# A change to a kernel

A Trainium2 kernel in Tile. Each change is traced through the code before it is run; then its result is given, and at the end why.

## The inputs

From the reference program:

~~~python
D_MODEL = 1024
BATCH = 1
SEQ = 2048
DEPTH = 1
HEAD_DIM = 64
N_HEADS = D_MODEL // HEAD_DIM
N_SB_HEADS = N_HEADS // 2
N_CA_HEADS = N_HEADS - N_SB_HEADS
D_SB = N_SB_HEADS * HEAD_DIM
D_CA = N_CA_HEADS * HEAD_DIM
D_IN = 3 * D_SB + 3 * D_CA
D_FF = 4 * D_MODEL
CHUNK = 64
LEFT_CHUNKS = 8
BAND = (LEFT_CHUNKS + 1) * CHUNK
REL_CLIP = 128
N_REL = 2 * REL_CLIP + 1
Q_BLOCK = 128
EPS = 1e-6
NEG_INF = -1e30
kernel_name = "hybrid_stickbreak_chunkrel_adaln_encoder"
_drawn_inputs = setup_inputs
def setup_inputs(seed: int = 0) -> dict:
    key = jax.random.key(seed)
    ks = jax.random.split(key, 16)
    f32 = jnp.float32
    x = jax.random.normal(ks[0], (BATCH, SEQ, D_MODEL), f32)
    c = jax.random.normal(ks[1], (BATCH, D_MODEL), f32)
    g_norm1 = 1.0 + 0.01 * jax.random.normal(ks[2], (DEPTH, D_MODEL), f32)
    w_in = jax.random.normal(ks[3], (DEPTH, D_MODEL, D_IN), f32) * D_MODEL ** -0.5
    g_q = 1.0 + 0.01 * jax.random.normal(ks[4], (DEPTH, HEAD_DIM), f32)
    g_k = 1.0 + 0.01 * jax.random.normal(ks[5], (DEPTH, HEAD_DIM), f32)
    rel_bias = 0.1 * jax.random.normal(ks[6], (DEPTH, N_CA_HEADS, N_REL), f32)
    w_o = jax.random.normal(ks[7], (DEPTH, D_MODEL, D_MODEL), f32) * D_MODEL ** -0.5
    g_norm2 = 1.0 + 0.01 * jax.random.normal(ks[8], (DEPTH, D_MODEL), f32)
    w1 = jax.random.normal(ks[9], (DEPTH, D_MODEL, D_FF), f32) * D_MODEL ** -0.5
    w2 = jax.random.normal(ks[10], (DEPTH, D_FF, D_MODEL), f32) * D_FF ** -0.5
    w_ada = jax.random.normal(ks[11], (DEPTH, D_MODEL, 6 * D_MODEL), f32) * (0.5 * D_MODEL ** -0.5)
    b_ada = 0.01 * jax.random.normal(ks[12], (DEPTH, 6 * D_MODEL), f32)
    return {"x": x, "c": c, "g_norm1": g_norm1, "w_in": w_in, "g_q": g_q, "g_k": g_k,
            "rel_bias": rel_bias, "w_o": w_o, "g_norm2": g_norm2, "w1": w1, "w2": w2,
            "w_ada": w_ada, "b_ada": b_ada}
def setup_inputs(seed=0):
    import zlib
    import numpy as np
    out = dict(_drawn_inputs(seed))
    spreads = {}
    factors = {'g_norm1': 8.0, 'g_q': 8.0, 'g_k': 8.0, 'rel_bias': 8.0, 'g_norm2': 8.0, 'b_ada': 3.443}
    for name, (base, spread) in spreads.items():
        noise = np.random.default_rng([zlib.crc32(name.encode()), seed]).standard_normal(out[name].shape)
        drawn = base * np.exp(spread * noise) if base else spread * noise
        out[name] = __import__('jax').numpy.asarray(drawn.astype(out[name].dtype))
    for name, factor in factors.items():
        out[name] = (out[name] * factor).astype(out[name].dtype)
    return out
~~~

## The kernel

This version passes the check below. Parts that the changes do not touch are left out, as marked.

~~~python
from contextlib import ExitStack
from itertools import product
import concourse.bass as bass
import concourse.tile as tile
from concourse import mybir
from concourse.masks import make_identity
from concourse._compat import with_exitstack
F32 = mybir.dt.float32
F32R = mybir.dt.float32r
BF16 = mybir.dt.bfloat16
AF = mybir.ActivationFunctionType
ALU = mybir.AluOpType
# ... lines 13 to 24 left out
CW = 256
# ... lines 26 to 33 left out
class Banks:
    def __init__(self, *homes):
        self.homes = list(homes)
    def tile(self, shape, dtype, tag, name):
        pl, tag, bufs = self.homes.pop(0)
        self.homes.append((pl, tag, bufs))
        return pl.tile(shape, dtype, tag=tag, name=name, bufs=bufs)
class Later:
    def __init__(self):
        self.jobs = []
    def add(self, ticks, job):
        self.jobs.append([ticks, job])
# ... lines 46 to 52 left out
    def flush(self):
        while self.jobs:
            self.jobs.pop(0)[1]()
@with_exitstack
def encoder_kernel(ctx, tc, xs, c, g1, g2, w_in, w_first, w_rest, gqk, bias, w_o, w1, w2, w_ada, b_ada, out):
# ... lines 58 to 68 left out
    ring = ctx.enter_context(tc.tile_pool(name="ring", bufs=3))
    padr = ctx.enter_context(tc.tile_pool(name="padr", bufs=1, side="right"))
    padr.tile([P, 56], F32, tag="pad", name="padr")
    pz = ctx.enter_context(tc.tile_pool(name="pz", bufs=4, space=PSUM))
    zb, db = (pz, "z", 4), (pz, "ps", 2)
    dense = Banks(db)
    hx = ctx.enter_context(ExitStack())
    hxp = hx.enter_context(tc.tile_pool(name="hxp", bufs=KT))
    def scratch(name, shape, *counts):
        return {i: dram.tile(shape, F32, name=name + "_".join(map(str, i))) for i in product(*map(range, counts))}
# ... lines 79 to 105 left out
    def column(tag):
        small[tag].append(small[tag].pop(0))
# ... lines 108 to 168 left out
    def mm3(ps, st_hi, st_lo, mv_hi, mv_lo, first, last, more=False):
        pe.matmul(ps, st_hi, mv_hi, start=first, stop=False, skip_group_check=more)
# ... lines 171 to 181 left out
    def residual(g, n, ps, xr):
        dve.scalar_tensor_tensor(xr, ps, mod[:, 2 * KT + n : 2 * KT + n + 1], xr, op0=ALU.mult, op1=ALU.add)
        stores.append(lambda: sp.dma_start(scr_x[g, n], xr))
# ... lines 185 to 191 left out
    if True:
# ... lines 193 to 195 left out
        np_ = pa.enter_context(tc.tile_pool(name="np_", bufs=2))
# ... lines 197 to 220 left out
                raws[key, 0] = ring.tile([P, KT, CW], F32, tag="r8", name=f"wr{key[0]}_{p}")
                src = w_in[p]
            else:
                raws[key, m] = ring.tile([P, KT // 2, TB], F32, tag="r8", name=f"wr{key[0]}_{p}_{m}")
# ... lines 225 to 231 left out
        def weight_parts(key, m):
            f, p = key
            w = w_tile(f"{f}_{p}_{m}")
            wts.setdefault(key, []).append(w)
# ... lines 236 to 251 left out
        def pump():
            while coming and free[0]:
                weight_parts(*coming.pop(0))
        scales = []
        def scale_last():
            for x in scales:
                x[0] += 1
            while scales and scales[0][0] == 2:
                scales.pop(0)[1]()
        def stage(nm):
            return stp.tile([P, 2, TB], F32R, tag="st", name=f"st{nm}")
        def project(key, tb, ht, last):
# ... lines 264 to 284 left out
            for tt in range(4):
# ... lines 286 to 318 left out
                def scale(tt=tt, ps=ps, y=y):
                    q = stp.tile([P, TB], F32, tag="qh", name=f"qh{nm}_{tt}", bufs=6)
                    qh.append(q)
# ... lines 322 to 325 left out
                scales.append([0, scale])
# ... lines 327 to 335 left out
        def prepare_wo(n):
            raw = stp.tile([P, KT, P], F32, tag="bg", name=f"wo{n}", bufs=2)
            sp.dma_start(raw, w_o[n])
            def rest():
# ... lines 340 to 343 left out
            behind.add(4, rest)
        def prepare_bias(h):
            b = stp.tile([P, WIN], F32, tag="bg", name=f"b{h}", bufs=2)
            sp.dma_start(b, bias[h])
            def rest():
# ... lines 349 to 351 left out
            behind.add(4, rest)
# ... lines 353 to 359 left out
        def load_raws(*q):
            while loads and len(raws) - sum(len(wts.get(k, ())) >= (4 if k[1] < 4 else 4 * m + 4) for k, m in raws) < 3:
                load_raw(*loads.pop(0), *q)
# ... lines 363 to 371 left out
        def start_norm(tb, wait, more):
# ... lines 373 to 381 left out
            norms.add(wait, second)
# ... lines 383 to 393 left out
                return [hxp.tile([P, 2, TB], F32R, tag="hx", name=f"ht{tb}_{k}") for k in range(KT)]
# ... lines 395 to 409 left out
        first = (2, 0, 1)
        wraw, adas = [], {}
        def load_first(k):
            if k % 2 == 0:
                wraw.append(ring.tile([P, 2, 3, CW], F32, tag="r8", name=f"wf{k}"))
# ... lines 415 to 474 left out
        pss = [b.tile([P, TB], F32, tag="ps", name=f"pq{p}_3_{n}") for b, (p, n) in zip((pp, pp, pq) * 2, product(first, range(2)))]
# ... lines 476 to 486 left out
        for k in range(KT):
# ... lines 488 to 492 left out
            rest = norm_apply(0, xts[3][k], k, hts[3], np_, "a3") if k else None
            for j in ((KT + k + 1, k + 1) if k else (1,)) if k + 1 < KT else ():
                ada_column(j, adas[j])
                if rest:
                    rest = rest()
            if rest:
                rest()
# ... lines 500 to 508 left out
            if k == KT - 3:
                load_raw(*loads.pop(0), osp)
# ... lines 511 to 514 left out
            for m, p in enumerate(first):
# ... lines 516 to 523 left out
            for m, p in enumerate(first) if k < 2 else ():
# ... lines 525 to 530 left out
        for m, p in enumerate(first):
# ... lines 532 to 535 left out
        for i in range(NH):
            todo.insert(6 * i + 2, (1.8, lambda i=i: prepare_bias(i)))
            todo.insert(6 * i + 5, (4.4, lambda i=i: prepare_wo(i)))
# ... lines 539 to 563 left out
            if (job, n) == ((1, 6, 1), 3):
                end_norm(0, hts[0], KT // 2, KT)
            if (job, n) == ((1, 6, 0), 1):
                sp.dma_start(scr_h, whole[0].bitcast(F32))
        def run_job(n):
            nonlocal credit
            key, t = jobs[n][:2], jobs[n][2]
            last = n + 1 == len(jobs) or jobs[n + 1][:2] != key
            load_raws()
            if last and key != keys[-1]:
                after = keys[keys.index(key) + 1]
                coming.extend((after, m) for m in range(len(wts.get(after, ())), count[after]))
            bank = project(key, t, hts[t], last)
            for b in range(2 if key[1] < 4 else 4):
                hook(jobs[n], b)
                next(bank)
                behind.tick()
                norms.tick()
                later.tick()
                credit += (2.4 if key[0] else 1.65) if key[1] > 3 else 1.0 * key[0]
                while todo and credit > 0:
                    cost, job = todo.pop(0)
                    job()
                    credit -= cost
            for _ in bank:
                pass
            assert not coming
        for n in range(len(jobs) - 1):
            run_job(n)
        for _, job in todo:
            job()
        todo.clear()
        behind.flush()
        affine(1)
    er.close()
    ph = ctx.enter_context(ExitStack())
    if True:
        kp0 = ph.enter_context(tc.tile_pool(name="kp0", bufs=3, side="right"))
        zp = ph.enter_context(tc.tile_pool(name="zp", bufs=6, side="right"))
        zw = ph.enter_context(tc.tile_pool(name="zw", bufs=12, side="right"))
        ppo = ctx.enter_context(tc.tile_pool(name="ppo", bufs=2, space=PSUM))
        ab = (ppo, "acc", 2)
        ldq = osp
        sp = nc.sync
        def load_q(ca, h, g):
            q = kp0.tile([P, 2, TB], F32R, tag="q", name=f"q{ca}_{h}_{g}")
            r = (h % 2) * HD
            for dup in range(2):
                ldq.dma_start(q[dup * HD : (dup + 1) * HD, :, :].bitcast(F32), scr_q[ca, g, h // 2][r : r + HD])
            return q
        def load_k(ca, h, tb, n, nm):
            k = (kp1 if ca else kp0).tile([P, n * TB], F32R, tag=f"k{ca}", name=f"k{ca}_{h}_{nm}")
            r = (h % 2) * HD
            for i in range(n):
                for l in range(2):
                    ldq.dma_start(
                        k[l * HD : (l + 1) * HD, i * TB : (i + 1) * TB].bitcast(F32),
                        scr_k[ca, tb + i, h // 2][l, r : r + HD],
                    )
            return k
        def load_v(ca, h, tb, n, nm):
            v = (kp1 if ca else kp0).tile([P, n * TB // P, 2 * HD], F32R, tag=f"v{ca}", name=f"v{ca}_{h}_{nm}", bufs=3 if ca == 0 else 2)
            for i in range(n):
                ldq.dma_start(
                    v[:, i * 4 : i * 4 + 4].bitcast(F32),
                    scr_v[ca, tb + i, h // 4][h % 4],
                )
            return v
        def finish(u):
            r = (u.h % 2) * HD
            q = HD - r
            if u.h % 2 == 0:
                pend["o", u.g] = op.tile([P, TB], F32, tag="o", name=f"o{u.nm}")
            o = pend["o", u.g]
            tmp = op.tile([P, TB], F32, tag="otmp", name=f"otmp{u.nm}")
            rows = slice(r, r + HD)
            act.copy(tmp[rows, :], u.acc[q : q + HD, :])
            def rest():
                act.copy(o[rows, :], u.acc[rows, :])
                soon.append(add)
# ... lines 644 to 651 stand in the diff
            os = fp.tile([P, 2, TB], F32R, tag="st", name=f"os{u.nm}")
            split(os[:, 0, :], os[:, 1, :], o, pool)
            q = act if u is units[-1] else pool if u.ca and u.g == 0 else sp
            q.dma_start(scr_m[u.g, u.ca * 4 + u.h // 2], os.bitcast(F32))
            if u.ca and u.h == NH - 1 and u.g > 0:
                filler.append(Filler(outproj, u.g))
        pend = {}
        class Unit:
            def __init__(self, h, g, first, last):
                self.h, self.g, self.first, self.last = h, g, first, last
                self.nm = f"{self.ca}_{h}_{g}"
                self.ws = []
                self.wt = {}
            def transposes(self, j):
                kb, q0, q1 = self.blocks[j]
                nm = f"{self.nm}_{kb}"
                wt = pz.tile([P, TB], F32, tag="z", name=f"wt{nm}")
                for qi in range(q0, q1):
                    pe.transpose(wt[:, qi * P : (qi + 1) * P], self.weights(qi, kb), ident)
                self.wt[j] = wt
            def parts(self, j):
                kb, q0, q1 = self.blocks[j]
                nm = f"{self.nm}_{kb}"
                wt = self.wt[j]
                wh = wtp.tile([P, TB], F32R, tag="wth", name=f"wth{nm}")
                wl = wtp.tile([P, TB], F32R, tag="wtl", name=f"wtl{nm}")
                cols = slice(q0 * P, q1 * P)
                split(wh[:, cols], wl[:, cols], wt[:, cols])
                self.wt[j] = (wh, wl, cols, kb)
            def values(self, j):
                if j == 0 and self.first:
                    pend["acc"] = ppo.tile([P, TB], F32, tag="acc", name=f"acc{self.nm}")
                self.acc = pend["acc"]
                wh, wl, cols, kb = self.wt.pop(j)
                end = self.last and j == len(self.blocks) - 1
# ... lines 687 to 693 stand in the diff
                self.c = c
                super().__init__(h, g, c == g, c == NTB - 1)
                self.nm += f"_{c}"
                self.diag = c == g
                self.weight = 0.7 if self.diag else 1.0
                self.blocks = [(kb, 0, kb + 1 if self.diag else 4) for kb in (3, 2, 1, 0)]
            def load(self):
                if self.first:
                    pend["q"] = load_q(0, self.h, self.g)
                    pend["last"] = [None] * 4
                self.q = pend["q"]
                self.carry = pend["last"]
                self.k = self.shared("k", lambda: load_k(0, self.h, self.c, 1, f"{self.g}_{self.c}"))
            def load_values(self):
                self.v = self.shared("v", lambda: load_v(0, self.h, self.c, 1, f"{self.g}_{self.c}"))
            def shared(self, what, get):
                if self.g < 3:
                    pend[what] = get()
                return pend[what]
            def scores(self, qi):
                nm = f"{self.nm}_{qi}"
                c0 = qi * P if self.diag else 0
                n = TB - c0
                self.z = z = pz.tile([P, TB], F32, tag="z", name=f"z{nm}")
                qs = slice(qi * P, (qi + 1) * P)
                pe.matmul(z[:, :n], self.q[:, 0, qs], self.k[:, c0:], start=True, stop=False)
                pe.matmul(z[:, :n], self.q[:, 1, qs], self.k[:, c0:], start=False, stop=True)
            def soft1(self, qi):
                nm = f"{self.nm}_{qi}"
                c0 = qi * P if self.diag else 0
                n = TB - c0
                z = self.z
                w = zw.tile([P, TB], F32, tag="w", name=f"b{nm}")
                pt = zp.tile([P, TB + 1], F32, tag="p", name=f"p{nm}")
                act.activation(z[:, :n], z[:, :n], AF.Sigmoid, scale=-0.125)
                before = ones[:, 0:1] if self.diag else self.carry[qi]
                pool.tensor_copy(pt[:, 0:1], before)
                op, begin = (ALU.max, masked[:, :n]) if self.diag else (ALU.add, zero.to_broadcast([P, n]))
                dve.tensor_tensor_scan(
                    pt[:, 1 : n + 1], z[:, :n], begin, 1.0 if self.diag else before, op0=ALU.mult, op1=op,
                )
                pool.tensor_tensor(w[:, :n], pt[:, :n], pt[:, 1 : n + 1], op=ALU.subtract)
                self.carry[qi] = pt[:, n : n + 1]
                self.ws.append((w, c0))
            def soft2(self, qi):
                pass
            def weights(self, qi, kb):
                w, c0 = self.ws[qi]
                return w[:, kb * P - c0 : (kb + 1) * P - c0]
        class CA(Unit):
            ca = 1
            def __init__(self, h, g):
                super().__init__(h, g, True, True)
                self.weight = 0.9 * (1 if g < NTB - 1 else 0.75)
                self.nk = min(2 * TB, S - g * TB)
                self.tails = {}
                order = [3] + [kb for kb in (4, 2, 1, 0, 5, 6, 7) if kb < self.nk // P]
                self.blocks = [(kb, max(0, kb - 4), min(4, kb + 1)) for kb in order]
            def load(self):
                h, g, nk = self.h, self.g, self.nk
                self.q = load_q(1, h, g)
                if g == 3:
                    k, self.bt = pend["ca"]
                    self.k = k[:, TB:]
                    return
                self.k = load_k(1, h, g, nk // TB, f"{g}")
                self.bt = op.tile([P, WIN], F32, tag="bias", name=f"bias{h}_{g}", bufs=2)
                n = min(WIN, nk)
                sp.dma_start(self.bt[:, :n], scr_b[h,][:, :n])
                pend["ca"] = self.k, self.bt
            def load_values(self):
                if self.g == 3:
                    self.v = pend["cav"][:, TB // P :]
                    return
                self.v = pend["cav"] = load_v(1, self.h, self.g, self.nk // TB, f"{self.g}")
            def size(self, qi):
                n = min(WIN, self.nk - qi * P)
                return n, NEAR if n > TB else n
            def scores(self, qi):
                nm = f"{self.nm}_{qi}"
# ... lines 774 to 785 left out
            def tail(self, qi):
# ... lines 787 to 790 left out
                if n > hn:
                    m = column("m0")
                    t = self.tails.pop(qi)
                    dve.tensor_tensor_reduce(s[:, hn:n], t, self.bt[:, hn:n], -1.0, 3e38, ALU.add, ALU.min, m)
                self.sm[qi] = (s, m)
            def soft1(self, qi):
# ... lines 797 to 801 left out
                self.s, m = self.sm.pop(qi)
# ... lines 803 to 808 left out
            def soft2(self, qi):
# ... lines 810 to 815 left out
                self.ws.append(e)
# ... lines 817 to 819 left out
                first.append(scale)
            def weights(self, qi, kb):
                return self.ws[qi][:, (kb - qi) * P : (kb - qi + 1) * P]
        RESTS = {"wait": 1, "start": 0}
# ... lines 824 to 826 left out
        class Filler:
# ... lines 828 to 831 left out
            def fetch(self, n):
                while len(self.tiles) < n:
                    pl = (hx2, hxp, hxp)[turn[0] % 3]
                    turn[0] += 1
                    for k in range(len(self.tiles), len(self.tiles) + KT // 2):
                        t = pl.tile([P, 2, TB], F32R, tag="hx", name=f"fx{turn[0]}_{k}")
                        sp.dma_start(t.bitcast(F32), self.src(k))
                        self.tiles.append(t)
# ... lines 840 to 843 left out
            def load(self):
                if self.loaders:
                    self.ws.append(self.loaders.pop(0)())
            def first(self):
                while self.loaders:
# ... lines 849 to 854 left out
        def fill_qkv(self, tb, ht, pieces):
# ... lines 856 to 858 left out
                w = ring.tile([P, KT // 2, 2, CW], F32R, tag="r8", name=f"fw{tb}_{piece}_{i}")
# ... lines 860 to 863 left out
                    w = ring.tile([P, 2, 2, TB], F32R, tag="r8", name=f"fw{tb}_{piece}_{k}")
                else:
                    pl = (hx2, hxp, hxp)[turn[0] % 3]
                    w = pl.tile([P, 1, 2, TB], F32R, tag="hx", name=f"fv{tb}_{piece}_{k}")
# ... lines 868 to 879 left out
            for n, piece in enumerate(pieces[1:], 1):
# ... lines 881 to 887 left out
                for t, job in zip(times, loads(piece)):
                    plan.setdefault(t, []).append((n, job))
# ... lines 890 to 892 left out
            for got in self.first():
                parts[0].update(got)
            yield "wait" if tb == 0 else "start"
            for at, (n, j) in enumerate(banks):
# ... lines 897 to 901 left out
                for k in range(KT):
                    for m, job in plan.pop((at, k), ()):
# ... lines 904 to 913 left out
                def keep(piece=piece, j=j, ps=ps, nm=nm, last=last):
                    if piece not in wide:
                        st = fp.tile([P, 2, TB], F32R, tag="st", name=f"st{nm}")
                        act.copy(st[:, 0, :], ps)
                        halves = [(st[:, 0, :], st[:, 1, :], ps)]
                    else:
                        if j % 2 == 0:
                            svs[:] = [
                                fp.tile([P, NH // 2, 2, 2, HD], F32R, tag="st", name=f"sv{nm}_{hf}") for hf in range(2)
                            ]
                        halves = [
                            (
                                sv[:, :, j % 2, 0, :], sv[:, :, j % 2, 1, :],
                                ps[:, hf * CW : (hf + 1) * CW].rearrange("p (h d) -> p h d", d=HD),
                            )
                            for hf, sv in enumerate(svs)
                        ]
                        for hi, lo, half in halves:
                            act.copy(hi, half)
                    parts = list(svs)
                    def rest():
                        for hi, lo, half in halves:
                            dve.tensor_tensor(lo, half, hi.bitcast(F32), op=ALU.subtract)
                        if piece not in wide:
                            at = (0, tb, piece % 2 * 2 + j)
                            to = scr_k[at].rearrange("l d t -> d l t") if piece // 2 else scr_q[at]
                            sp.dma_start(to, st.bitcast(F32))
                        elif j % 2:
                            for hf, sv in enumerate(parts):
                                sp.dma_start(
                                    scr_v[piece // 6, tb, hf][:, :, j - 1 : j + 1, :].rearrange("h p t e -> p h (t e)"),
                                    sv.rearrange("p h t l d -> p h (t l d)").bitcast(F32),
                                )
                        if last:
                            have.add((piece, tb))
                    soon.append(rest)
                keep.bank = True
                yield keep
        def outproj(self, g):
            def load(n):
                w = ring.tile([P, 2, KT, P], F32R, tag="r8", name=f"ow{g}_{n}")
# ... lines 955 to 959 left out
            ws = self.first()
            rx = load_residual(g, 0, xrp)
            yield "wait"
            for n in range(KT):
                w, xr = ws.pop(0), rx
                if g == 1:
                    resident[n] = w
                if n + 2 < KT:
                    ws.append(load(n + 2))
# ... lines 969 to 980 left out
        def finish_row(g, n, ps, xr):
            residual(g, n, ps, xr)
            if g < 2 and drain:
                return
            stores.pop()()
            if g < 2:
                return
            def square():
                sq = rows[g] if n == 0 else op.tile([P, TB], F32, tag="otmp", name=f"sq{g}_{n}")
                act.activation(sq, xr, AF.Square)
                if n:
                    soon.append(lambda: add(sq))
            def add(sq):
                pool.tensor_tensor(rows[g], rows[g], sq, op=ALU.add)
                if n == KT - 1:
                    later.add(14 if g == 3 else 3, second)
            def second():
                pv = norm_columns(dense, rows[g], f"m{g}")
                def powers():
                    y = norm_powers(op, pv, f"m{g}")
                    later.add(2, lambda: spread(y))
                later.add(1, powers)
            def spread(y):
                dg = op.tile([P, TB], F32, tag="otmp", name=f"ndgm{g}").rearrange("p (a b) -> p a b", b=P)
                def part(i):
                    dve.tensor_tensor(
                        dg[:, i : i + 2], ident.unsqueeze(1).to_broadcast([P, 2, P]),
                        y[:, i : i + 2].unsqueeze(2).to_broadcast([P, 2, P]), op=ALU.mult,
                    )
                part(0)
                later.add(1, lambda: part(2))
                later.add(3, lambda: third(dg))
            def third(dg):
                pr = dense.tile([P, TB], F32, tag="ps", name=f"prm{g}")
                for i in range(4):
                    pe.matmul(pr[:, i * P : (i + 1) * P], ones, dg[:, i, :], start=True, stop=True)
                later.add(1, lambda: dve.tensor_copy(rows[g], pr))
            if n == 0:
                rows[g] = rp.tile([P, TB], F32, tag="r", name=f"r{g}")
            soon.append(square)
        LAG = 8
        STEPS = 4
        AVLAG = 3
        CAP = 5
        units = []
        for gs in ((2, 3), (1,), (0,)):
            units += [SB(h, g, c) for h in range(NH) for g in gs for c in range(g, NTB)]
            units += [CA(h, g) for h in range(NH) for g in gs]
        have = set()
        def step_shares(units, work):
            def pace(n):
                return 0.109 if n <= 2 * 128 - 20 else n * 0.000417 + 0.0135
            def vec(n):
                return n * 0.00105 + 0.08
            def scores(u, qi):
                if not u.ca:
                    n = TB - (qi * P if u.diag else 0)
                    return 2 * pace(n), n * 0.00227 + 0.1
                n, hn = u.size(qi)
                tail = n - hn
                return 2 * pace(hn) + (4 * pace(tail) if tail and qi < 2 else 0), n * 0.0013 + 0.5
            own, vector = [], []
            total = STEPS * len(units)
            for i in range(total + LAG):
                t = v = 0.0
                if i + 1 < total:
                    t += scores(units[(i + 1) // STEPS], (i + 1) % STEPS)[0]
                if i < total:
                    v += scores(units[i // STEPS], i % STEPS)[1]
                if i >= LAG:
                    u, st = units[(i - LAG) // STEPS], (i - LAG) % STEPS
                    nb = len(u.blocks)
                    for kb, q0, q1 in u.blocks[nb * st // STEPS : nb * (st + 1) // STEPS]:
                        t += (q1 - q0) * 0.109 + 2 * pace((q1 - q0) * P)
                        v += vec((q1 - q0) * P)
                own.append(t)
                vector.append(v)
            scale = (work * 0.227 + sum(own)) / sum(vector)
            return [max(0.15, scale * v - t) for v, t in zip(vector, own)]
        filler = [Filler(fill_qkv, 1, hts[1], (2, 3, 10, 0, 1)), Filler(fill_qkv, 0, None, (2, 3, 4, 10, 0, 1))]
        work = 14 * 48.0 + 5 * KT * KT * 3 / 2
        shares = step_shares(units, work)
        weight = sum(shares)
        credit = 0.0
        rest = 0
        late, soon, first, heavy = [], [], [], []
        def fill(part, more=0):
            nonlocal credit, rest, work, weight
            credit = min(credit, CAP) + part * (work - credit) / (weight * 0.95) + more
            weight -= part
            rest = max(0, rest - 1)
            while credit >= 1 and filler and not rest:
                got = next(filler[0].gen, None)
                if got is None:
                    filler.pop(0)
                elif got == "ahead":
                    for f in filler[1:2]:
                        f.ahead()
                elif callable(got):
                    soon.append(got)
                    rest = 1
                elif got in RESTS:
                    rest = RESTS[got]
                else:
                    credit -= got
                    work -= got
        def force(f):
            got = next(f.gen, None)
            if callable(got):
                got()
            return None if got is None else callable(got)
        def load(u):
            need = (10,) if u.ca else (2, 3, 0, 1) + ((4,) if u.g == 0 else ())
            if u.g < 2:
                while not all((p, u.g) in have for p in need):
                    while soon or heavy:
                        (heavy or soon).pop(0)()
                    force(filler[0])
            u.load()
        def value(u, j):
            u.values(j)
        VST = 2
        AHEAD = 2
        for u in units[:AHEAD]:
            load(u)
        for _ in range(2):
            filler[0].load()
        run_job(len(jobs) - 1)
        units[0].scores(0)
        later.flush()
        pa.close()
        hx2 = hx.enter_context(tc.tile_pool(name="hx2", bufs=KT // 2))
        xrp = hx.enter_context(tc.tile_pool(name="xrp", bufs=3))
        kp1 = ph.enter_context(tc.tile_pool(name="kp1", bufs=3, side="right"))
        op = ph.enter_context(tc.tile_pool(name="op", bufs=2))
        pado = ph.enter_context(tc.tile_pool(name="pado", bufs=1))
        pado.tile([P, 80], F32, tag="pad", name="pado")
        fp = ph.enter_context(tc.tile_pool(name="fp", bufs=4))
        wtp = ph.enter_context(tc.tile_pool(name="wtp", bufs=4))
        dgp = ph.enter_context(tc.tile_pool(name="dgp", bufs=1))
        masked = dgp.tile([P, TB], F32, name="masked")
        pool.memset(masked, 1.0)
        pool.affine_select(
            out=masked, in_=masked, pattern=[[-1, TB]], base=0, channel_multiplier=1, compare_op=ALU.is_ge, fill=0.0,
        )
        ldq = sp
        steps = [(u, st) for u in units for st in range(STEPS)]
        turns = {STEPS * n: 4 if u.ca else 8 for n, u in enumerate(units) if n and u.ca != units[n - 1].ca}
        for i in range(len(steps) + LAG):
            if i % STEPS == 0:
                if i // STEPS + AHEAD < len(units):
                    load(units[i // STEPS + AHEAD])
            vi = i - VST
            if vi >= 0 and vi % STEPS == 0 and vi // STEPS < len(units):
                units[vi // STEPS].load_values()
            front, fs = steps[i] if i < len(steps) else (None, 0)
            back, bs = steps[i - LAG] if i >= LAG else (None, 0)
            done = list(soon)
            soon.clear()
            js = []
            if back is not None:
                nb = len(back.blocks)
                js = range(nb * bs // STEPS, nb * (bs + 1) // STEPS)
            for j in js:
                back.transposes(j)
            if front is not None:
                front.soft1(fs)
            while first:
                first.pop(0)()
            for j in js:
                back.parts(j)
                late.append((back, j))
            if front is not None:
                front.soft2(fs)
            for job in done:
                if hasattr(job, "bank"):
                    heavy.append(job)
                else:
                    job()
            short = front is not None and not front.ca and front.diag and fs > 1
            for _ in range(max(0, len(heavy) - 3) if short else min(len(heavy), 1 + (len(heavy) > 3))):
                heavy.pop(0)()
            while len(late) > AVLAG:
                value(*late.pop(0))
            if i + 1 < len(steps):
                u, st = steps[i + 1]
                u.scores(st)
            fill(shares[i], turns.get(i, 0))
            later.tick()
        for u, j in late:
            value(u, j)
        while soon or heavy:
            (heavy or soon).pop(0)()
        later.flush()
    sp = osp
    drain.append(True)
    ph.close()
    NP = DFF // P // 2
    HK = KT // 2
    PLAIN = (1, 6)
    DOUBLE = (7, 2, 5, 3, 4)
    OUTER = (1, 5, 6, 3, 7, 2, 4)
    OUTER_NAME = {1: "11", 2: "12", 4: "22"}
    HOME = {1: 1, 2: 1, 5: 5, 3: 5, 6: 6, 7: 6, 4: 6}
    HP = NP // 2
    CN = TB // 2
    scr_t = {(i, pr): dram.tile([P, HP, CN], F32, name=f"scr_t{i}_{pr}") for i in DOUBLE for pr in (3, 5, 6, 7)}
    scr_hid = scratch("scr_hid", [P, 2, TB], 2, 8, NP // 2)
    scr_s = scratch("scr_s", [P, 2, TB], 7, NP // 2)
    pm = ctx.enter_context(ExitStack())
    if True:
        opp = pm.enter_context(tc.tile_pool(name="opp", bufs=8, side="right"))
        tp = pm.enter_context(tc.tile_pool(name="tp", bufs=7, side="right"))
        spare = pm.enter_context(tc.tile_pool(name="spare", bufs=1, side="right"))
        accp = pm.enter_context(tc.tile_pool(name="accp", bufs=12, side="right"))
        hop = {k: pm.enter_context(tc.tile_pool(name=f"hop{k}", bufs=1, side="right")) for k in range(2)}
        np2 = pm.enter_context(tc.tile_pool(name="np2", bufs=2, side="right"))
        pp = Banks(zb, zb, ab, db, zb, zb, ab, db)
        fresh, seeded = Banks(zb, zb, db), Banks(ab)
        def operand(src, nm, eng=None, dst=None):
            o = opp.tile([P, 2, TB], F32R, tag="op", name=f"op{nm}") if dst is None else dst
            split(o[:, 0, :], o[:, 1, :], src, eng)
            return o
        homes = [ring, ring, spare, ring]
        def raw_pair(shape, dtype, name):
            homes.append(homes.pop(0))
            return homes[-1].tile(shape, dtype, tag="r8", name=name)
        def column_sum(eng, out, a, b, op):
            eng.tensor_tensor(out, a, b, op=op)
            return out
        def temp(nm):
            return tp.tile([P, TB], F32, tag="t", name=f"t{nm}")
        def kept(nm):
            return accp.tile([P, TB], F32, tag="c", name=f"c{nm}")
        def bank(nm, banks=pp):
            return banks.tile([P, TB], F32, tag="ps", name=f"ps{nm}")
        steps, jobs = [], {}
        def at(n, job):
            jobs.setdefault(n, []).append(job)
        hops = {}
        def norm2(tb, step):
            acc = rp.tile([P, TB], F32, tag="r", name=f"r{tb}")
            xs = {}
            def load(k):
                xs[k] = temp(f"xn{tb}_{k}")
                sp.dma_start(xs[k], scr_x[tb, k])
            def add(k):
                x = xs.pop(k)
                act.activation(x if k else acc, x, AF.Square)
                if k:
                    dve.tensor_tensor(acc, acc, x, op=ALU.add)
            def second():
                dg = norm_rstd(padl, fresh, acc, f"m{tb}", None, np2.tile([P, TB], F32, tag="ndg", name=f"ndgm{tb}", bufs=1))
                def third():
                    pr = bank(f"r{tb}", fresh)
                    for i in range(4):
                        pe.matmul(pr[:, i * P : (i + 1) * P], ones, dg[:, i, :], start=True, stop=True)
                    dve.tensor_copy(acc, pr)
                    rows[tb] = acc
                later.add(6, third)
            for k in range(KT):
                at(step + 3 * k, lambda k=k: load(k))
                at(step + 3 * k + 4, lambda k=k: add(k))
            at(step + 3 * KT + 4, lambda: later.add(3, second))
        def right_blocks(mb, k, home):
            y = {}
            tiles = [(nm, 2 * mb + tb, k + HK * kk) for nm, tb, kk in (("11", 1, 0), ("12", 0, 0), ("21", 1, 1), ("22", 0, 1))]
            def load():
                for nm, tb, kk in tiles:
                    y[nm] = home(f"y{mb}_{k}_{nm}")
                    sp.dma_start(y[nm], scr_x[tb, kk])
            def high(i, nm):
                hops[i, k] = hop[k].tile([P, 2, TB], F32R, tag=f"h{i}_{k}", name=f"h{mb}_{i}_{k}")
                act.copy(hops[i, k][:, 0, :], y[nm])
            def low(i, nm):
                dve.tensor_tensor(hops[i, k][:, 1, :], y[nm], hops[i, k][:, 0, :].bitcast(F32), op=ALU.subtract)
# ... lines 1257 to 1282 left out
            def rest():
# ... lines 1284 to 1299 left out
            return load, scale, mixed, rest, multiply, shift, begin, lambda: next(steps_of)
# ... lines 1301 to 1308 left out
        class First(Step):
# ... lines 1310 to 1314 left out
            def ready(self):
                return OUTER_NAME.get(self.i, self.i) in First.pair.get((self.mb, self.j), ())
            def prepare(self, home=None):
# ... lines 1318 to 1320 left out
                self.w = operand(d[OUTER_NAME.get(i, i)], f"w{self.nm}", dst=home)
# ... lines 1322 to 1343 left out
            def run(self):
# ... lines 1345 to 1366 left out
                if i == 2:
                    c11 = self.hidden(kept(f"y{nm}"), 1, ps)
                    def rest():
                        c12, c22 = d["c12"], d["c22"]
                        t1 = column_sum(dve, kept(f"a{nm}"), c12, c11, ALU.subtract)
                        self.keep(5, t1)
                        d["t2"] = column_sum(dve, kept(f"b{nm}"), c22, t1, ALU.subtract)
                        self.keep(6, d["t2"])
                        self.keep(7, column_sum(dve, c12, c22, c12, ALU.subtract))
                    later.add(3, rest)
                if i == 4:
                    c21 = self.hidden(kept(f"z{nm}"), 2, ps)
                    def end():
                        self.keep(4, column_sum(dve, kept(f"e{nm}"), c21, d["t2"], ALU.subtract))
                        del First.pair[self.mb, self.j]
                    later.add(3, end)
            def hidden(self, c, i=None, src=None):
                if src is not None:
                    act.activation(c, src, AF.Relu)
                def square():
# ... lines 1387 to 1389 left out
                    if i:
                        later.add(2, lambda: self.keep(i, c))
                later.add(2, square)
                return c
            def keep(self, i, src):
                dst = scr_hid[self.mb, i, self.j // 2][:, self.j % 2, :]
                o = First.others.pop((self.mb, self.j, i), None)
                if o is None:
                    sp.dma_start(dst, src)
                    return
                column_sum(dve, o, src, o, ALU.subtract)
                later.add(2, lambda: sp.dma_start(dst, o))
# ... lines 1402 to 1404 left out
        def second_sums(j, step):
            t = []
            def load():
                t.append(raw_pair([P, 2, 2, TB], F32, f"w2s_{j}"))
# ... lines 1409 to 1492 left out
        def outer_sums(i, m, step):
            t = []
            def load():
                t.append(raw_pair([P, 2, 2, TB], F32, f"wt{i}_{m}"))
# ... lines 1497 to 1513 left out
        def narrow_sums(i, k, step):
            t = []
            r, s = {2: (0, 1), 4: (1, 1)}[i]
            def load():
                for a in range(2):
                    t.append(temp(f"wn{i}_{k}_{a}"))
# ... lines 1520 to 1529 left out
        class Outer(Step):
# ... lines 1531 to 1573 left out
            def end(self, n):
# ... lines 1575 to 1578 left out
                for b, done in {5: (("22", 0),), 6: (("12", 0),), 3: (("12", 1),), 7: (("22", 1),), 2: (("11", 1),), 4: (("21", 1),)}.get(pr, ()):
# ... lines 1580 to 1584 left out
            def load_x(self, b):
                home = kept if self.i in (5, 7) and b in ("22", "11") else temp
                for n in range(2):
                    Outer.outs[b, n] = []
                    for r, odd in {2: ((0, 1),), 3: ((0, 0),), 4: ((1, 1),), 7: ((1, 1), (1, 0)), 5: ((0, 0), (1, 0))}[self.i]:
# ... lines 1590 to 1592 left out
                        Outer.outs[b, n].append((x, mb, row, odd, self.i in (2, 3, 4) or (self.i == 5 and r > 0)))
# ... lines 1594 to 1620 left out
        class Mixed(Step):
# ... lines 1622 to 1630 left out
            def load(self):
                g, n = self.g, self.n
                self.w = resident.pop(n, None)
                if self.w is None:
                    self.w = ring.tile([P, 2, KT, P], F32R, tag="r8", name=f"wo{g}_{n}")
# ... lines 1636 to 1640 left out
            def run(self):
# ... lines 1642 to 1649 left out
                later.add(2, stores.pop())
# ... lines 1651 to 1656 left out
        for mb in (1, 0):
# ... lines 1658 to 1679 left out
            if mb:
# ... lines 1681 to 1691 left out
                rest = len(steps)
                lent = lambda nm: rp.tile([P, TB], F32, tag="r", name=nm)
                for n in range(HK):
                    update(1, n, rest + 4 + 12 * n, lent, True)
# ... lines 1696 to 1698 left out
        def plain_loads(f, leads):
            for m in range(0, NP, 2):
                at(f + m - (leads.pop(0) if leads else 7), steps[f + m].load)
# ... lines 1702 to 1724 left out
        left = filler.pop(0)
        def row():
            while force(left) is False:
                pass
            while len(stores) > 2:
                stores.pop(0)()
# ... lines 1731 to 1742 left out
        while row() is not None:
            pass
        while stores:
            stores.pop(0)()
# ... lines 1747 to 1759 left out
        for n, s in enumerate(steps):
            while nxt is not None and ready - used + nxt.tiles <= 8 and nxt.ready():
# ... lines 1762 to 1767 left out
            for job in jobs.get(n, ()):
                job()
            if n == KT - 1:
                firsts = spare.tile([P, 2, 2, TB], F32R, tag="r8", name="opr")
# ... lines 1772 to 1816 left out
~~~

## The check

Each version is built for the chip and then run in the instruction-level simulator with its race detector on. The run must end, and the outputs must be finite and agree with the reference within bounds. A version can fail by a data race, a semaphore race, a deadlock, NaN or inf, wrong values, a read of memory that it has not written, or a refusal by the build. The simulator fills memory that was never written with NaN and refuses most reads of bytes that still belong to an earlier tile. Tile gives a tile its slot at its first write; tiles of one tag take their slots in the order in which the code first writes them, while other ready work may be reordered; a deadlock over slots is found when the kernel is built.

## Change 1, to the kernel above

~~~diff
--- before.py
+++ after.py
@@ -644,8 +644,8 @@
             def add():
                 pool.tensor_tensor(o[rows, :], o[rows, :], tmp[rows, :], op=ALU.add)
                 if u.h % 2:
-                    wait({3: 6, 0: 2}.get(u.g, 4) - 1, lambda: heavy.append(lambda: keep(u, o)))
-            heavy.append(rest)
+                    wait({3: 6, 0: 2}.get(u.g, 4), lambda: heavy.append(lambda: keep(u, o)))
+            heavy.insert(0, rest)
         def wait(steps, job):
             soon.append(job if steps == 1 else lambda: wait(steps - 1, job))
         def keep(u, o):
@@ -687,7 +687,7 @@
                 pe.matmul(self.acc[:, cols], self.v[:, kb, :], wh[:, cols], start=self.first and j == 0, stop=False)
                 pe.matmul(self.acc[:, cols], self.v[:, kb, :], wl[:, cols], start=False, stop=end)
                 if end:
-                    soon.append(lambda: heavy.append(lambda: finish(self)))
+                    soon.append(lambda: heavy.insert(0, lambda: finish(self)))
         class SB(Unit):
             ca = 0
             def __init__(self, h, g, c):
~~~

### Trace

1. Hunk by hunk.
 - Hunk 1a: in `add`, the delay before `keep(u, o)` joins `heavy` grows by one: 6 instead of 5 for g=3, 2 instead of 1 for g=0, 4 instead of 3 otherwise. It touches how long an `o` tile lives (`op`, tag "o", 2 slots).
 - Hunk 1b: `rest` goes to the front of `heavy`. It touches the second read of `u.acc`, the first write of `o`, and `otmp`.
 - Hunk 2: `finish` goes to the front of `heavy`. It touches `acc` (`ppo`, 2 banks) and the place of the filler's bank jobs, which read `ps` (2 banks).
 - No shape, operand or engine changes.

2. Delay of 1. `wait(steps, job)` appends the job itself at steps == 1 and otherwise a lambda that counts down. With 2, 4 or 6 it ends at 1; no value reaches 0. The count terminates, also under `while soon or heavy`.

3. Can two finishes change places, since the front is last-in first-out?
 - In the SB part units end 4 or more steps apart.
 - In the CA part for g in (2,3), g=2 has 8 blocks and g=3 has 4. With `AVLAG = 3` the last g=2 value runs about 3 steps after the next unit starts, and the spacings are about 3 and 5 steps.
 - Each step pops at least one job, except when `short` (two steps, fs 2 and 3) and three or fewer are held.
 - A finish therefore leaves before the next arrives. Its `rest` might be overtaken by the next unit's finish, but that unit has another g and another `pend["o", u.g]`.
 - The odd head of the same g comes at least 8 steps later in that part. In the g=1 and g=0 CA parts units are 4 steps apart, so `rest` has run by then.
 `pend["o", u.g]` is set before the odd head reads it.

4. Data order within one head: `finish` writes `tmp`; `rest` writes `o[rows]` and only then does `soon.append(add)`; `add` reads both and only then starts the wait to `keep`. Each is queued by its predecessor, so moving to the front cannot invert them. Both row halves of `o` are written before the split reads it.

5. Is a bank job starved, so that a third `ps` is written first? A finish and its `rest` cost two pops per unit, and above three held jobs a step that is not `short` pops two. A held bank job keeps its `ps` bank longer. If a later `ps` matmul is traced before that copy, its first write waits for the slot; by data, the copy needs only matmuls already traced plus an `st` slot. No data dependence runs from the copy to the waiting matmul. Draining in `load(u)` pops `heavy` until empty, so `have` is still filled.

6. Lifetime of `o`, g=3 in the CA part. Let finish pop at step s with no bank job in the way.
 - `rest` runs at s+1 and `add` at s+2 with wait 6; the countdown ends and `heavy.append(keep)` runs at s+8.
 - The next CA g=3 unit is 8 steps later, so its finish is inserted at the front at s+8. It pops at s+8, its `rest` at s+9, and `keep` at s+10.
 - With the odd head first and the next even head second, the new `o` is first written in trace order before the old `o` is split. Before the change keep reached the list at s+7, ahead.
 - Two slots: one holds the new g=2 `o`, the other the old g=3 `o`. The new first write must wait for the old tile's release.

7. Does that close a cycle?
 - The waiting instruction is `act.copy(o[rows, :], u.acc[rows, :])`. The release needs `split(os[:, 0, :], os[:, 1, :], o, pool)`.
 - That split reads the old `o`, complete since s+2, and writes `os` in tag "st". Earlier `st` tiles end in stores and in copies out of `ps`; none reads the new `o`.
 - Instructions that are ready may go ahead of one that lacks a slot, even on one engine, so the split can be placed first. Tag "o" is still first written in code order.
 - The body of `split` is left out. On the printed operands no edge goes back to the new `o`.
 The inversion costs waiting, and leaves residual risk of a build deadlock.

8. `acc`: finish and `rest` now come earlier, so the two banks free sooner. Both reads are ordinary tile accesses that Tile orders against the next accumulation.

9. `scr_m` and outproj: `filler.append(Filler(outproj, u.g))` stays inside `keep` after its store. Keeps still append in order, and those of one g share one delay, so every `scr_m[u.g, ...]` store is traced before outproj reads it. For g=0 the closing loop empties both lists before `ph.close()`.

10. Weighing: no value, shape or operand changes, and Tile derives every wait. The riskiest new access is the g=3 `o` written in trace order before the previous `o` is split; it closes because `split(..., o, pool)` depends on nothing behind that write. The forecast is a pass, with a slot deadlock as the alternative.

Verdict before the run: it passes the check (chance of passing: 66 in 100).

### Result

The version deadlocked.

~~~text
DeadlockException: Deadlock detected!
Tile o1_0_3_6877 (needed by I-6909, InstTensorCopy from kernel.py::33) is waiting for a slot of tag 'o' of pool 'op' (bufs=2); all of that tag's slots are held by o0_6_3_3_6291, o1_0_2_6751.
Tile wt1_1_3_1_6974 (needed by I-6975, InstMatmult from kernel.py::33) is waiting for a slot of tag 'z' of pool 'pz' (bufs=4); all of that tag's slots are held by cz1_2_3_1_6946, cz1_2_3_2_6968, wt1_1_3_2_6952, wt1_1_3_3_6923.
Tile q1_4_2_7022 (needed by I-7023, InstDMACopy from kernel.py::612) is waiting for a slot of tag 'q' of pool 'kp0' (bufs=3); all of that tag's slots are held by q1_2_3_6661, q1_3_2_6768, q1_3_3_6920.
Tile bias4_2_7030 (needed by I-7031, InstDMACopy from kernel.py::762) is waiting for a slot of tag 'bias' of pool 'op' (bufs=2); all of that tag's slots are held by bias2_2_6507, bias3_2_6776.
Tile v1_3_2_7111 (needed by I-7112, InstDMACopy from kernel.py::627) is waiting for a slot of tag 'v1' of pool 'kp1' (bufs=2); all of that tag's slots are held by v1_1_2_6595, v1_2_2_6853.
Tile fw0_3_1_7177 (needed by I-7178, InstDMACopy from kernel.py::860) is waiting for a slot of tag 'r8' of pool 'ring' (bufs=3); all of that tag's slots are held by fw0_2_0_6424, fw0_2_1_6590, fw0_3_0_7017.
Tile k1_5_2_7284 (needed by I-7285, InstDMACopy from kernel.py::619) is waiting for a slot of tag 'k1' of pool 'kp1' (bufs=3); all of that tag's slots are held by k1_2_2_6502, k1_3_2_6771, k1_4_2_7025.
Tile k0_1_1_1_8447 (needed by I-8448, InstDMACopy from kernel.py::619) is waiting for a slot of tag 'k0' of pool 'kp0' (bufs=3); all of that tag's slots are held by k0_0_1_1_8061, k0_0_1_2_8206, k0_0_1_3_8308.
Tile v0_1_1_1_8713 (needed by I-8714, InstDMACopy from kernel.py::627) is waiting for a slot of tag 'v0' of pool 'kp0' (bufs=3); all of that tag's slots are held by v0_0_1_1_8388, v0_0_1_2_8500, v0_0_1_3_8604.
[cut]
~~~

## Trying a fix

`o1_0_3`, a copy, finds both slots of tag `o` held by `o0_6_3_3` and `o1_0_2`. If the last SB finish pops at step s, `rest` runs at s+1, `add` at s+2, and delay 6 queues `keep` at s+8. There the next g=3 finish enters ahead of it; popping it puts its `rest` at the front too. The new `o` is therefore written in code before the split that releases `o0_6_3_3`, as step 6 found. Step 7 lets the split overtake; the still-held `wt1_1_3_3` makes it likely that copies behind the blocked one stay behind it. The longer delay together with both front insertions set this off. The cut list hides later waits. A repair can emit `keep` before that `rest`; calling it when the countdown ends does so, without a third slot.

~~~diff
--- before.py
+++ after.py
@@ -645,5 +645,5 @@
                 pool.tensor_tensor(o[rows, :], o[rows, :], tmp[rows, :], op=ALU.add)
                 if u.h % 2:
-                    wait({3: 6, 0: 2}.get(u.g, 4), lambda: heavy.append(lambda: keep(u, o)))
+                    wait({3: 6, 0: 2}.get(u.g, 4), lambda: keep(u, o))
             heavy.insert(0, rest)
         def wait(steps, job):
~~~

At s+8 the `done` loop calls `keep` before any entry of `heavy` is popped, so the old `o` is split before the new `rest`, even when two entries pop. The lengthened delays and front insertions stay. New risk: `os` can come before a bank job's subtraction and store, with four `st` slots; for a piece not in `wide` those need no later copy, so its slots should free. A wait over `ps` hidden by the first fault remains possible. A pass is likely. Chance of passing: 81 in 100.

The patched version passed the check.

The run confirms that emitting `keep` at the end of its countdown closes the deadlock; the patched version was not run on a chip. It cures the fault for the check and keeps the longer delays and the front insertions. It gives up the pacing of `keep` through `heavy`, for every g. Joining `heavy` at the front at s+7 would also put `keep` first by the same count. That copies queue behind the blocked one remains a guess, since lines of the kernel are left out.

## Why change 1 failed

Rule, from the message: a first write with all its tag's slots held waits. Here the release is emitted behind that write, and a release that is not reached leaves the wait unending. Which edge holds `keep` back is not printed.

In the passing kernel, with no bank job in the way, a wait of 5 appended `keep` at s+7, one step before the next g=3 finish, and first-in first-out `heavy` kept it ahead of that finish and its `rest`.

On a chip. The build stops while the instructions are being ordered, so no program exists and nothing reaches a chip.

The trace in hindsight. Step 7 went wrong. Step 6 had the inversion, "`keep` at s+10" after the new `rest` at s+9, and named the two tiles in the slots.

Step 7 then closed it with "Instructions that are ready may go ahead of one that lacks a slot, even on one engine, so the split can be placed first". That took the reordering for granted, with the body of `split` unseen. Its "no edge goes back to the new `o`" counted data edges, and did not establish that the later release could be reached. Step 10 repeated the dismissal.

The printed code showed the danger: two "o" slots, a delay raised from 5 to 6 against a spacing of 8, and `heavy.append` for `keep` beside `heavy.insert(0, ...)` for both `finish` and `rest`.

Step 2 checked only that the countdown ends. Step 3's "4 or more steps apart" is off by one where the SB part ends: `SB(7, 2, 3)` and `SB(7, 3, 3)` end 3 steps apart, because the CA unit of g=2 that follows adds two blocks a step and pushes the last values out sooner. The failure does not rest on it.

To carry over. When a change delays a tile's last reader or moves a later first write of the same tag ahead in a job queue, count steps to see whether the release is still emitted before the write that needs the slot. Do not count on the scheduler to reorder the release forward.
